# Evacuation of the input projection's last K chunk: part of the PSUM sums added into the projection tiles by accumulating DMA

A Trainium2 kernel in Tile, reviewed for correctness before it was run.

## The reference

~~~python
import jax, jax.numpy as jnp
from jax import lax
import numpy as np
D_MODEL = 2048
BATCH = 1
SEQ = 256
DEPTH = 1
D_MIX = D_MODEL
CONV_W = D_MIX // 2
CONV_GROUPS = 16
GLA_HEADS = 4
GLA_DV = D_MIX - CONV_W
HEAD_V = GLA_DV // GLA_HEADS
GLA_DK = GLA_DV // 2
HEAD_K = GLA_DK // GLA_HEADS
GATE_RANK = 16
GATE_TAU = 16
CHUNK = 64
CONV_K = 3
D_FF = 5632
EPS = 1e-6
D_IN = 3 * CONV_W + 2 * GLA_DK + 2 * GLA_DV + GATE_RANK
kernel_name = "hybrid_conv_gla_convffn_adaln"
def rmsnorm(x, w):
    x32 = x.astype(jnp.float32)
    y = x32 * lax.rsqrt(jnp.mean(x32 * x32, axis=-1, keepdims=True) + EPS)
    return (y * w.astype(jnp.float32)).astype(x.dtype)
def causal_dwconv3(u, w):
    s = u.shape[1]
    up = jnp.pad(u, ((0, 0), (CONV_K - 1, 0), (0, 0)))
    return up[:, :s] * w[0] + up[:, 1:s + 1] * w[1] + up[:, 2:] * w[2]
def gla_chunked(q, k, v, log_a):
    bsz, s, h, dk = q.shape
    dv = v.shape[-1]
    nc = s // CHUNK
    def to_chunks(t):
        return t.reshape(bsz, nc, CHUNK, h, t.shape[-1]).transpose(1, 0, 3, 2, 4).astype(jnp.float32)
    mask = jnp.tril(jnp.ones((CHUNK, CHUNK), dtype=bool))[None, None, :, :, None]
    def step(state, inp):
        qc, kc, vc, gc = inp
        b = jnp.cumsum(gc, axis=2)
        diff = b[:, :, :, None, :] - b[:, :, None, :, :]
        decay = jnp.exp(jnp.where(mask, diff, -jnp.inf))
        scores = jnp.einsum('bhid,bhjd,bhijd->bhij', qc, kc, decay)
        o = jnp.einsum('bhij,bhje->bhie', scores, vc) + jnp.einsum('bhid,bhde->bhie', qc * jnp.exp(b), state)
        b_last = b[:, :, -1:, :]
        state = jnp.exp(b_last[:, :, 0, :])[..., None] * state + jnp.einsum(
            'bhjd,bhje->bhde', kc * jnp.exp(b_last - b), vc)
        return state, o
    state0 = jnp.zeros((bsz, h, dk, dv), jnp.float32)
    _, o = lax.scan(step, state0, (to_chunks(q), to_chunks(k), to_chunks(v), to_chunks(log_a)))
    return o.transpose(1, 0, 3, 2, 4).reshape(bsz, s, h, dv)
def hybrid_mixer(h, w_in, conv_w, gate_w2, gate_b, gla_norm_w, w_out):
    bsz, s, _ = h.shape
    proj = h @ w_in
    splits = np.cumsum([CONV_W, CONV_W, CONV_W, GLA_DK, GLA_DK, GLA_DV, GLA_DV])
    cb, cc, cx, q, k, v, r, a_lr = jnp.split(proj, splits, axis=-1)
    y_conv = cb * causal_dwconv3(cc * cx, conv_w)
    log_a = jax.nn.log_sigmoid((a_lr @ gate_w2 + gate_b).astype(jnp.float32)) / GATE_TAU
    q = q.reshape(bsz, s, GLA_HEADS, HEAD_K) * (HEAD_K ** -0.5)
    k = k.reshape(bsz, s, GLA_HEADS, HEAD_K)
    v = v.reshape(bsz, s, GLA_HEADS, HEAD_V)
    log_a = log_a.reshape(bsz, s, GLA_HEADS, HEAD_K)
    o = gla_chunked(q, k, v, log_a).astype(h.dtype)
    o = rmsnorm(o, gla_norm_w) * jax.nn.silu(r.reshape(bsz, s, GLA_HEADS, HEAD_V))
    y_gla = o.reshape(bsz, s, GLA_DV)
    return jnp.concatenate([y_conv, y_gla], axis=-1) @ w_out
def conv_ffn(h, w_up, ffn_conv_w, w_down):
    u = causal_dwconv3(h @ w_up, ffn_conv_w)
    g, val = jnp.split(u, 2, axis=-1)
    return (jax.nn.silu(g) * val) @ w_down
def setup_inputs(seed: int = 0) -> dict:
    key = jax.random.key(seed)
    ks = jax.random.split(key, 20)
    n = jax.random.normal
    f = jnp.float32
    L = DEPTH
    return {
        "x": n(ks[0], (BATCH, SEQ, D_MODEL), f),
        "c": n(ks[1], (BATCH, D_MODEL), f),
        "w_mod": n(ks[2], (L, D_MODEL, 6 * D_MODEL), f) * (0.5 * D_MODEL ** -0.5),
        "b_mod": 0.01 * n(ks[3], (L, 6 * D_MODEL), f),
        "mix_pre_w": 1.0 + 0.05 * n(ks[4], (L, D_MODEL), f),
        "mix_post_w": 1.0 + 0.05 * n(ks[5], (L, D_MODEL), f),
        "w_in": n(ks[6], (L, D_MODEL, D_IN), f) * D_MODEL ** -0.5,
        "conv_w": n(ks[7], (L, CONV_K, CONV_W), f) * CONV_K ** -0.5,
        "gate_w2": n(ks[8], (L, GATE_RANK, GLA_DK), f) * GATE_RANK ** -0.5,
        "gate_b": 0.01 * n(ks[9], (L, GLA_DK), f),
        "gla_norm_w": 1.0 + 0.05 * n(ks[10], (L, HEAD_V), f),
        "w_out": n(ks[11], (L, D_MIX, D_MODEL), f) * D_MIX ** -0.5,
        "ffn_pre_w": 1.0 + 0.05 * n(ks[12], (L, D_MODEL), f),
        "ffn_post_w": 1.0 + 0.05 * n(ks[13], (L, D_MODEL), f),
        "w_up": n(ks[14], (L, D_MODEL, 2 * D_FF), f) * D_MODEL ** -0.5,
        "ffn_conv_w": n(ks[15], (L, CONV_K, 2 * D_FF), f) * CONV_K ** -0.5,
        "w_down": n(ks[16], (L, D_FF, D_MODEL), f) * D_FF ** -0.5,
    }
def reference(x, c, w_mod, b_mod, mix_pre_w, mix_post_w, w_in, conv_w, gate_w2, gate_b, gla_norm_w,
              w_out, ffn_pre_w, ffn_post_w, w_up, ffn_conv_w, w_down):
    c_act = jax.nn.silu(c)
    for l in range(DEPTH):
        mod = (c_act @ w_mod[l] + b_mod[l])[:, None, :]
        sh_m, sc_m, g_m, sh_f, sc_f, g_f = jnp.split(mod, 6, axis=-1)
        h = rmsnorm(x, mix_pre_w[l]) * (1 + sc_m) + sh_m
        y = hybrid_mixer(h, w_in[l], conv_w[l], gate_w2[l], gate_b[l], gla_norm_w[l], w_out[l])
        x = x + g_m * rmsnorm(y, mix_post_w[l])
        h = rmsnorm(x, ffn_pre_w[l]) * (1 + sc_f) + sh_f
        y = conv_ffn(h, w_up[l], ffn_conv_w[l], w_down[l])
        x = x + g_f * rmsnorm(y, ffn_post_w[l])
    return x
_drawn_inputs = setup_inputs
def setup_inputs(seed=0):
    import zlib
    import numpy as np
    out = dict(_drawn_inputs(seed))
    spreads = {}
    factors = {'b_mod': 3.431,
     'mix_post_w': 3.486,
     'gate_b': 8.0,
     'gla_norm_w': 7.809,
     'ffn_pre_w': 2.985,
     'ffn_post_w': 3.92}
    for name, (base, spread) in spreads.items():
        noise = np.random.default_rng([zlib.crc32(name.encode()), seed]).standard_normal(out[name].shape)
        drawn = base * np.exp(spread * noise) if base else spread * noise
        out[name] = __import__('jax').numpy.asarray(drawn.astype(out[name].dtype))
    for name, factor in factors.items():
        out[name] = (out[name] * factor).astype(out[name].dtype)
    return out
~~~

## The kernel before

This version passed the check below.

Parts that the change does not touch are left out, as marked.

~~~python
from contextlib import ExitStack
import concourse.bass as bass
from concourse import mybir
from concourse._compat import with_exitstack
F32 = mybir.dt.float32
F32R = mybir.dt.float32r
BF16 = mybir.dt.bfloat16
U8 = mybir.dt.uint8
AF = mybir.ActivationFunctionType
ALU = mybir.AluOpType
AX = mybir.AxisListType
P = 128
D = 2048
T = 256
KT = D // P
DFF = 5632
EPS = 1e-6
NMIX = 48
HEADS = 4
TAU = 16.0
QS = 128.0 ** -0.5
CHUNKS = (2, 4, 5, 5)
PLAIN = ()
NMASK = 6
XRE = 5
NA = 10
G0 = 3
SQ = 1
LEAD = 2
S0 = 61
R0 = 1
ORD = (5, 0, 11, 16, 1, 12, 6, 17, 2, 13, 7, 18, 3, 14, 8, 19, 4, 15, 9, 20, 10, 21)
NBIG = 20
XLD = (4, 8)
NLD = (9, 13)
GATE = (18, 19, 20, 21)
SILU = (17, 18)
CONV = (9, 12, 13, 15)
MODS = (10, 22, 32, 48, 68)
CHUNK1 = 12
BUSY_TAIL = (15, 16, 17)
F2_AT = (68, 73, 16)
FULL = (5, 9, 13)
FULL1 = ()
FULL2 = ()
NRAW = 6
NHI = 3
NLO = 3
NHF = 3
BUSY = (9, 1, 3)
WSLOT = 4
GATE1 = 4
class Unit:
    def __init__(self, prep, low, mm, fin=()):
        self.prep, self.low, self.mm, self.fin = prep, low, mm, fin
        self.early, self.pre, self.mid, self.late = [], [], [], []
        self.hold = 0
def spread(steps, units):
    places = [p for u in units for p in (u.early, u.mid)]
    for i, f in enumerate(steps):
        places[i * len(places) // len(steps)].append(f)
def drive(units):
    due = {}
    n = len(units)
    for i, u in enumerate(units):
        for f in u.early:
            f()
        if u.hold in (0, 5) and i + 2 < n:
            units[i + 2].prep()
        if u.hold in (0, 3) and i + 1 < n:
            units[i + 1].low()
        for f in u.pre:
            f()
        u.mm()
        for f in u.mid:
            f()
        if u.hold in (1, 2):
            units[i + 2].prep()
        for f in due.pop(i, ()):
            f()
        for f in u.late:
            f()
        for lag, f in enumerate(u.fin):
            due.setdefault(i + 1 + lag, []).append(f)
    for i in sorted(due):
        for f in due[i]:
            f()
@with_exitstack
def layer_kernel(ctx: ExitStack, tc, x, c, w_mod, b_mod, mix_pre_w, mix_post_w, w_in, conv_w, gate_w2, gate_b,
                 gla_norm_w, w_out, ffn_pre_w, ffn_post_w, w_up, ffn_conv_w, w_down, ident_in, masks_in, out):
    nc = tc.nc
    x, out = x[0], out[0]
    w_mod, w_in, w_out, w_up, w_down = w_mod[0], w_in[0], w_out[0], w_up[0], w_down[0]
    const = ctx.enter_context(tc.tile_pool(name="const", bufs=1))
    small = ctx.enter_context(tc.tile_pool(name="small", bufs=1))
    big = ctx.enter_context(tc.tile_pool(name="big", bufs=NBIG))
    wts = ctx.enter_context(tc.tile_pool(name="wts", bufs=2))
    dram = ctx.enter_context(tc.tile_pool(name="dram", bufs=1, space=bass.MemoryType.DRAM))
    psp = ctx.enter_context(tc.tile_pool(name="psp", bufs=8, space=bass.MemoryType.PSUM))
    uid = [0]
    def nm(s):
        uid[0] += 1
        return f"{s}_{uid[0]}"
    def slot(shape, dt=F32):
        return big.tile(shape, dt, tag="big", name=nm("big"))
    def bank(shape):
        return psp.tile(shape, F32, tag="ps", name=nm("ps"))
    def col(n, name, dt=F32):
        return const.tile([P, n], dt, tag=name, name=name)
    def raw_tile(shape):
        return wts.tile(shape, F32, tag="raw", name=nm("raw"), bufs=NRAW)
    def stt(o, a, s, b, op0=ALU.mult, op1=ALU.add):
        nc.vector.scalar_tensor_tensor(o, a, s, b, op0=op0, op1=op1)
    def high(raw, shape):
        hi = wts.tile(shape, F32R, tag="wh", name=nm("wh"), bufs=NHI)
        nc.scalar.copy(hi, raw)
        return hi
    def low(raw, hi, shape):
        lo = wts.tile(shape, F32R, tag="wl", name=nm("wl"), bufs=NLO)
        nc.vector.tensor_sub(lo, raw, hi.bitcast(F32))
        return lo
    c_sb = col(KT, "c_sb")
    nc.scalar.dma_start(c_sb, c.rearrange("b (p j) -> p (b j)", j=KT))
    c_act = col(KT, "c_act")
    nc.scalar.activation(c_act, c_sb, AF.Silu)
    eps_t = col(1, "eps_t")
    nc.vector.memset(eps_t, EPS)
    warm = col(1, "warm")
    nc.scalar.activation(warm, eps_t, AF.Sqrt)
    w_mod_v = w_mod.rearrange("(p j) (s n) -> p j s n", j=KT, s=6)
    b_mod_v = b_mod.rearrange("l (s n) -> l s n", s=6)
    def mod_steps(s0, n, a, w, nj, lag=0):
        accs, cur, rows = [], {}, []
        def use(j, r):
            stt(cur["acc"], r, c_act[:, j:j + 1], cur["acc"])
        def step(j):
            if j >= KT:
                use(*rows.pop(0))
                return
            if j == 0:
                acc = cur["acc"] = (slot([P, n, w]) if n * w <= 1024 else
                                    wts.tile([P, n, w], F32, tag="macc", name=nm("macc"), bufs=2))
                accs.extend(acc[:, s, :] for s in range(n))
                nc.gpsimd.memset(acc, 0.0)
                nc.gpsimd.dma_start(acc[0:1, :, :], b_mod_v[:, s0:s0 + n, a:a + w])
            m = nj if j < KT - nj or nj < 4 else 2
            if j % m == 0:
                cur["r"] = raw_tile([P, m, n, w])
                if m == 1:
                    nc.sync.dma_start(cur["r"][:, 0, :, :], w_mod_v[:, j, s0:s0 + n, a:a + w])
                else:
                    for s in range(n):
                        nc.sync.dma_start(cur["r"][:, :, s, :], w_mod_v[:, j:j + m, s0 + s, a:a + w])
            rows.append((j, cur["r"][:, j % m, :, :]))
            if j >= lag:
                use(*rows.pop(0))
        return accs, [lambda j=j: step(j) for j in range(KT + lag)]
    W0 = CHUNKS[0] * P
    first_acc = slot([P, 2, W0])
    first_b = slot([1, 2, W0])
# ... lines 161 to 175 left out
    ident = col(P, "ident")
    nc.gpsimd.dma_start(ident, ident_in)
    nc.gpsimd.dma_start(first_b, b_mod_v[:, 0:2, 0:W0])
    ones = col(P, "ones")
    nc.gpsimd.memset(ones, 1.0)
    ones_r = col(P, "ones_r", F32R)
    nc.vector.tensor_copy(ones_r, ones)
# ... lines 183 to 189 left out
    NSV = 58
    sv_r = const.tile([NSV, P], F32, tag="sv_r", name="sv_r")
# ... lines 192 to 199 left out
    fcw = const.tile([P, 3, 88], F32, tag="fcw", name="fcw")
    def load_fcw():
        fr = slot([88, 3, P])
        nc.gpsimd.dma_start(fr, ffn_conv_w.rearrange("l k (o p) -> (l o) k p", p=P))
        ps = bank([P, 3, 88])
        for k in range(3):
            nc.tensor.transpose(ps[:, k, :], fr[:, k, :], ident[:88, :88])
        nc.scalar.copy(fcw, ps)
    gla = {}
    alr_w = const.tile([P, KT, 16], F32, tag="alr_w", name="alr_w")
    def load_small():
        nc.gpsimd.dma_start(sv_r[0:16, :], mix_pre_w.rearrange("l (o p) -> (l o) p", p=P))
        nc.gpsimd.dma_start(sv_r[16:32, :], ffn_pre_w.rearrange("l (o p) -> (l o) p", p=P))
        nc.gpsimd.dma_start(sv_r[32:56, :], conv_w.rearrange("l k (o p) -> (l k o) p", p=P))
        nc.gpsimd.dma_start(sv_r[56:58, :], gla_norm_w.rearrange("l (o p) -> (l o) p", p=P))
    def load_gate():
        gw = gla["w"] = slot([17, 512])
        nc.gpsimd.dma_start(gw[0:16, :], gate_w2[0])
        nc.gpsimd.dma_start(gw[16:17, :], gate_b)
    def load_x(t):
        for h in range(2):
            xs[t][h] = slot([P, 1024])
            nc.sync.dma_start(xs[t][h], x[t * P:(t + 1) * P, h * 1024:(h + 1) * 1024])
    masks = const.tile([P, NMASK, P], U8, tag="masks", name="masks")
    def load_masks():
        masks_f = slot([P, NMASK, P])
        nc.gpsimd.dma_start(masks_f, masks_in)
        nc.gpsimd.tensor_copy(masks, masks_f)
    reset = col(T, "reset")
    nc.gpsimd.memset(reset, 1.0)
    for i in range(4):
        nc.gpsimd.memset(reset[:, i * 64:i * 64 + 1], 0.0)
    def split_acc(accs):
        n = len(accs)
        hi = wts.tile([P, n, 2048 // n], F32R, tag="wh", name=nm("wh"), bufs=NHI)
        lo = wts.tile([P, n, 2048 // n], F32R, tag="wl", name=nm("wl"), bufs=NLO)
        for s in range(n):
            nc.scalar.copy(hi[:, s, :], accs[s])
        for s in range(n):
            nc.vector.tensor_sub(lo[:, s, :], accs[s], hi[:, s, :].bitcast(F32))
            accs.append((hi[:, s, :], lo[:, s, :]))
    def mod_columns(accs, n, pre, tagname):
        ash = const.tile([P, 2 * n], F32, tag=tagname, name=nm("ash"))
        st = {}
        def products(tiles=None):
            r = ones if len(accs) == 2 else ones_r
            if "ps" not in st:
                st["ps"] = bank([P, 4 * n + P])
            for o in (range(2 * n) if tiles is None else tiles):
                cs = slice((o % n) * P, (o % n + 1) * P)
                terms = (accs[o // n],) if len(accs) == 2 else accs[2 + o // n]
                for j, t in enumerate(terms):
                    nc.tensor.matmul(st["ps"][:, 2 * o:2 * o + P], t[:, cs], r, start=j == 0, stop=j == len(terms) - 1)
        def columns():
            nc.vector.tensor_copy(ash[:, :n], st["ps"][:, 0:2 * n:2])
            stt(ash[:, n:], st["ps"][:, 2 * n:4 * n:2], 1.0, pre, ALU.add, ALU.mult)
        return ash, products, columns
    def mod_rows(accs, post, tiles):
        parts = []
        def load():
            parts.extend(tiles())
            for h, g in enumerate(parts):
                nc.gpsimd.dma_start(g, post[:, h * 1024:(h + 1) * 1024].rearrange("a n -> (a n)")
                                    .partition_broadcast(P))
        sums = {}
        def products(h):
            terms, r = (accs[1], ones_r) if len(accs) == 2 else ((accs[0],), ones)
            for q in range(2):
                cs = slice(h * 1024 + q * 512, h * 1024 + (q + 1) * 512)
                ps = sums[h, q] = bank([P, 512])
                for j, term in enumerate(terms):
                    nc.tensor.matmul(ps, r, term[:, cs], start=j == 0, stop=j == len(terms) - 1)
        def used(h):
            for q in range(2):
                s = slice(q * 512, (q + 1) * 512)
                nc.vector.tensor_mul(parts[h][:, s], sums[h, q], parts[h][:, s])
            gpw[h] = parts[h]
        return load, products, used
    def std_of(ss, n, name):
        s1 = small.tile([P, 1], F32, tag=name + "s", name=nm(name))
        nc.vector.tensor_reduce(s1, ss[:, :n], AX.X, ALU.add)
        r = small.tile([P, 1], F32, tag=name + "r", name=nm(name))
        nc.scalar.activation(r, s1, AF.Sqrt, bias=eps_t, scale=1.0 / D)
        return r
    def part_of(ss, n, name):
        b = small.tile([P, 1], F32, tag=name + "b", name=nm(name))
        if n > 2:
            nc.vector.tensor_reduce(b, ss[:, :n - 1], AX.X, ALU.add)
            nc.vector.tensor_scalar(b, b, 1.0 / D, EPS, op0=ALU.mult, op1=ALU.add)
        else:
            nc.vector.tensor_scalar(b, ss[:, 0:1], 1.0 / D, EPS, op0=ALU.mult, op1=ALU.add)
        return b
    def root_of(ss, n, b, name):
        r = small.tile([P, 1], F32, tag=name + "r", name=nm(name))
        nc.scalar.activation(r, ss[:, n - 1:n], AF.Sqrt, bias=b, scale=1.0 / D)
        return r
    def rstd_of(ss, n, name):
        r = std_of(ss, n, name)
        nc.vector.reciprocal(r, r)
        return r
    def warm_sqrt():
        w = small.tile([P, 1], F32, tag="warm", name=nm("warm"))
        nc.scalar.activation(w, eps_t, AF.Sqrt)
    def square_sum(src, dst):
        jk = wts.tile([P, 512], BF16, tag="junk", name=nm("junk"), bufs=1)
        nc.scalar.activation(jk[:, :src.shape[-1]], src, AF.Square, accum_out=dst)
    def norm_squares(t, name):
        ss = small.tile([P, 4], F32, tag=name + "ss", name=nm(name))
        for h in range(4):
            square_sum(xs[t][h // 2][:, (h % 2) * 512:(h % 2 + 1) * 512], ss[:, h:h + 1])
        return ss
    def turn_norm(src, kts, ps=None, ts=(0, 1)):
        ps = ps or bank([P, 2, T])
        for i, k in enumerate(kts):
            for t in ts:
                nc.tensor.transpose(ps[:, i, t * P:(t + 1) * P], src[t][k // 8][:, (k % 8) * P:(k % 8 + 1) * P], ident)
        return ps
    def modulate(ps, kts, ash, n, base, hf):
        for i, k in enumerate(kts):
            b = k - base
            nc.scalar.activation(hf[:, i, :], ps[:, i, :], AF.Identity,
                                 bias=ash[:, b:b + 1], scale=ash[:, n + b:n + b + 1])
    def act_high(kts, hf, hts):
        j, i0, m = kts[0] // 2, kts[0] % 2, len(kts)
        if j not in hts:
            hts[j] = slot([P, 2, 2, T], F32R)
        d, src = hts[j][:, i0:i0 + m, :, :], hf[:, :m, :]
        nc.scalar.copy(d[:, :, 0, :], src)
        return d, src
    def act_low(d, src):
        nc.vector.tensor_sub(d[:, :, 1, :], src, d[:, :, 0, :].bitcast(F32))
    def hf_tile():
        return wts.tile([P, 2, T], F32, tag="hf", name=nm("hf"), bufs=NHF)
    def pairs(a, b):
        res = []
        while a < b:
            e = min(b, a - a % 2 + 2)
            res.append(tuple(range(a, e)))
            a = e
        return res
    bounds = [0]
    for n in CHUNKS:
        bounds.append(bounds[-1] + n)
    names = ("cb0", "cb1", "cc0", "cc1", "cx0", "cx1", "q", "k", "v0", "v1", "r0", "r1")
    proj = {}
    alr = const.tile([17, T], F32, tag="alr", name="alr")
    nc.gpsimd.memset(alr, 1.0)
    hts, h32 = {}, {}
    hf0 = slot([P, CHUNKS[0], T])
    written, left = set(), {}
    def evac(ci, pair, ps):
        name = names[pair // 2]
        if name not in proj:
            proj[name] = slot([P, 4, T])
        dst = proj[name][:, (pair % 2) * 2:(pair % 2) * 2 + 2, :]
        if pair not in written:
            written.add(pair)
            nc.scalar.activation(dst, ps, AF.Copy, scale=QS if name == "q" else 1.0)
        elif name == "q":
            stt(dst, ps, QS, dst)
        else:
            nc.vector.tensor_add(dst, dst, ps)
    def modulate_chunk(ci, ash, early=None):
        k0, k1 = bounds[ci], bounds[ci + 1]
        kept = []
        def at_once():
            n = CHUNKS[0]
            for kts in pairs(k0, k1):
                ps, hf = early.pop(0), hf0[:, kts[0]:kts[-1] + 1, :]
                d = hts[kts[0] // 2] = slot([P, 2, 2, T], F32R)
                ab = [(ash[:, n + k:n + k + 1], ash[:, k:k + 1]) for k in kts]
                for i, (a, b) in enumerate(ab):
                    nc.scalar.activation(d[:, i, 0, :], ps[:, i, :], AF.Identity, bias=b, scale=a)
                for i, (a, b) in enumerate(ab):
                    nc.vector.tensor_scalar(hf[:, i, :], ps[:, i, :], a, b, op0=ALU.mult, op1=ALU.add)
                    h32.setdefault(ci, {})[kts[i]] = hf[:, i, :]
                act_low(d, hf)
                kept.append((kts, hf, None))
        def first():
            if early:
                at_once()
                return
            for kts in pairs(k0, k1):
                ps = turn_norm(xs, kts)
                hf = hf_tile()
                modulate(ps, kts, ash, CHUNKS[ci], k0, hf)
                for i, k in enumerate(kts):
                    h32.setdefault(ci, {})[k] = hf[:, i, :]
                kept.append((kts, hf, act_high(kts, hf, hts)))
        def second():
            for kts, hf, parts in kept:
                if parts:
                    act_low(*parts)
                for i, k in enumerate(kts):
                    gate_terms.append((k, hf[:, i, :]))
        return first, second
    gate_terms, gate_ps = [], []
    def gate_products():
        ps = bank([P, T])
        for i, (k, h) in enumerate(gate_terms):
            nc.tensor.matmul(ps[:16, :], alr_w[:, k, :], h, start=i == 0, stop=i == len(gate_terms) - 1)
        gate_ps.append((ps, gate_terms[0][0] == 0))
        gate_terms.clear()
    def gate_sum():
        ps, is_first = gate_ps.pop(0)
        if is_first:
            nc.vector.tensor_copy(alr[:16, :], ps[:16, :])
        else:
            nc.vector.tensor_add(alr[:16, :], alr[:16, :], ps[:16, :])
    def in_units(ci):
        k0, n = bounds[ci], CHUNKS[ci]
        if ci == 0:
            groups = [tuple(range(g, g + 4)) for g in list(range(0, 24, 4)) + list(range(44, 20, -4))]
        elif ci == 1:
            groups = [tuple(range(g, g + 4)) for g in list(range(24, 48, 4)) + list(range(0, 24, 4))]
        elif ci == 2:
            groups = [tuple(range(g, g + 3)) for g in list(range(21, -1, -3)) + list(range(45, 23, -3))]
        else:
            groups = [tuple(range(g, g + 3)) for g in (24, 27, 30, 33)] + [(36, 37), (38, 39)]
            for o, m in ((0, 3), (3, 3), (6, 2)):
                groups += [tuple(range(g + o, g + o + m)) for g in (8, 16, 0)]
            groups += [(40, 41, 42), (43, 44, 45), (46, 47)]
        keep = ((12, 13, 14, 15), (8, 9, 10, 11), (12, 13, 14), ())[ci]
        banks, done, begun, more = {}, {}, {}, {}
        def unit(tiles, plain, by_parts=False):
            m = len(tiles)
            cur = {}
            def prep():
                r = slot([P, n, m * P]) if ci == 0 and tiles[0] < 4 * WSLOT else raw_tile([P, n, m * P])
                nc.sync.dma_start(r, w_in[k0 * P:(k0 + n) * P, tiles[0] * P:(tiles[-1] + 1) * P]
                                  .rearrange("(k p) n -> p k n", p=P))
                cur["w"] = (r,) if plain else (high(r, [P, n, m * P]),)
                cur["r"] = r
            def lows():
                if not plain:
                    cur["w"] += (low(cur["r"], cur["w"][0], [P, n, m * P]),)
            def mm():
                w = cur["w"]
                for o, nt in enumerate(tiles):
                    if nt // 2 not in banks:
                        more[nt // 2] = nt // 2 in left
                        banks[nt // 2] = left.pop(nt // 2) if more[nt // 2] else bank([P, 2, T])
                if by_parts:
                    for j, (wi, xl) in enumerate(((0, 0), (1, 0), (0, 1))):
                        for kk in range(n):
                            for o, nt in enumerate(tiles):
                                nc.tensor.matmul(banks[nt // 2][:, nt % 2, :], w[wi][:, kk, o * P:(o + 1) * P],
                                                 hts[(k0 + kk) // 2][:, (k0 + kk) % 2, xl, :],
                                                 start=(j == 0 and kk == 0 and nt % 2 == 0),
                                                 stop=(j == 2 and kk == n - 1 and nt % 2 == 1))
                    return
                for o, nt in enumerate(tiles):
                    ps = banks[nt // 2][:, nt % 2, :]
                    cs = slice(o * P, (o + 1) * P)
                    for kk in range(n):
                        k = k0 + kk
                        st = kk == 0 and not begun.get(nt // 2) and not more[nt // 2]
                        sp = kk == n - 1 and begun.get(nt // 2) == 1 and nt // 2 not in keep
                        if plain:
                            nc.tensor.matmul(ps, w[0][:, kk, cs], h32[ci][k], start=st, stop=sp)
                        else:
                            ht = hts[k // 2]
                            nc.tensor.matmul(ps, w[0][:, kk, cs], ht[:, k % 2, 0, :], start=st, stop=False)
                            nc.tensor.matmul(ps, w[0][:, kk, cs], ht[:, k % 2, 1, :], start=False, stop=False)
                            nc.tensor.matmul(ps, w[1][:, kk, cs], ht[:, k % 2, 0, :], start=False, stop=sp)
                    begun[nt // 2] = begun.get(nt // 2, 0) + 1
                    if begun[nt // 2] == 2 and nt // 2 in keep:
                        left[nt // 2] = banks[nt // 2]
            def fin():
                for p in dict.fromkeys(nt // 2 for nt in tiles):
                    done[p] = done.get(p, 0) + sum(nt // 2 == p for nt in tiles)
                    if done[p] == 2 and p not in keep:
                        evac(ci, p, banks[p])
            return Unit(prep, lows, mm, [fin])
        return [unit(g, i in (PLAIN, FULL1, FULL2, FULL)[ci], ci == 0 and i == 0) for i, g in enumerate(groups)]
    mts = {}
    def conv_pair(i):
        s = slice((i % 2) * 2, (i % 2) * 2 + 2)
        def first():
            cb, cc, cx = (proj[n + str(i // 2)][:, s, :] for n in ("cb", "cc", "cx"))
            nc.vector.tensor_mul(cc, cc, cx)
            for j in range(2):
                nc.scalar.activation(cx[:, j, :], cc[:, j, :], AF.Copy, scale=conv_c(2, 2 * i + j))
        def second():
            cb, cc, cx = (proj[n + str(i // 2)][:, s, :] for n in ("cb", "cc", "cx"))
            for tap, d in ((1, 1), (0, 2)):
                for j in range(2):
                    stt(cx[:, j, d:], cc[:, j, :T - d], conv_c(tap, 2 * i + j), cx[:, j, d:])
            nc.vector.tensor_mul(cb, cb, cx)
            mts[i] = slot([P, 2, 2, T], F32R)
            nc.scalar.copy(mts[i][:, :, 0, :], cb)
        def third():
            cb = proj["cb" + str(i // 2)][:, s, :]
# ... lines 493 to 520 left out
    def gla_gate4():
        b, (qb, kb) = gla["b"], gla["qk"]
        for h in range(HEADS):
            nc.vector.tensor_tensor_scan(b[:, h, :], reset, kb[:, h, :], 0.0, ALU.mult, ALU.add)
    def gla_v(t):
        v = gla.setdefault("v", {})
        v[t] = slot([P, 1024])
        for g in range(2):
            ps = bank([P, 4, P])
            for i in range(4):
                nc.tensor.transpose(ps[:, i, :], proj[f"v{g}"][:, i, t * P:(t + 1) * P], ident)
            nc.scalar.copy(v[t][:, g * 512:(g + 1) * 512], ps)
    def gla_s():
        sa = slot([P, 2, HEADS, P])
        gla["s"] = [sa[:, 0, :, :], slot([P, HEADS, P]), sa[:, 1, :, :]]
        nc.gpsimd.memset(sa, 0.0)
    def gla_scores(kb, qb, jt, it):
        ps = bank([P, HEADS, P])
# ... lines 539 to 544 left out
    def gla_level(lv):
# ... lines 546 to 549 left out
        def diff():
# ... lines 551 to 553 left out
            if lv < 6:
                v3 = lambda a: flat(a).rearrange("p (n m) -> p n m", m=2 * w)
                r = halves(b, w)[:, :, 0, w - 1:w].to_broadcast([P, 512 // w, 2 * w])
                nc.vector.tensor_sub(v3(kq), v3(b), r)
            elif lv == 6:
                bl, kl = halves(b, w), halves(kq, w)
                r = bl[:, :, 0, w - 1:w].to_broadcast([P, 8, w])
# ... lines 561 to 567 left out
        def decay():
            b, kq, q, k = tensors()
            if lv == 0:
                r = halves(b, 1)
                nc.vector.tensor_sub(halves(kq, 1)[:, :, 1, :], r[:, :, 1, :], r[:, :, 0, :])
                nc.scalar.activation(halves(kq, 1)[:, :, 1, :], halves(kq, 1)[:, :, 1, :], AF.Exp, scale=1.0 / TAU)
            elif lv < 6:
                nc.scalar.activation(halves(kq, w)[:, :, 0, :], halves(kq, w)[:, :, 0, :], AF.Exp, scale=-1.0 / TAU)
                nc.scalar.activation(halves(kq, w)[:, :, 1, :], halves(kq, w)[:, :, 1, :], AF.Exp, scale=1.0 / TAU)
            elif lv == 6:
                kl = halves(kq, w)[:, :, 0, :]
                nc.scalar.activation(kl, kl, AF.Exp, scale=-1.0 / TAU)
# ... lines 580 to 584 left out
        def mult():
            b, kq, q, k = tensors()
            for a, i in ((k, 0), (q, 1)):
                if lv == 0 and i == 0:
                    continue
                d = halves(kq, w)[:, :, i, :]
                nc.vector.tensor_mul(d, d, halves(a, w)[:, :, i, :])
        def products():
            b, kq, q, k = tensors()
            if lv == -1:
                pss.extend(gla_scores(k, q, t, t) for t in range(2))
            elif lv == 7:
                pss.append(gla_scores(kq, kq, 0, 1))
            else:
                pss.extend(gla_scores(k if lv == 0 else kq, kq, t, t) for t in range(2))
        def put():
            s = gla["s"]
            if lv == 7:
                nc.scalar.copy(s[1], pss[0])
                return
            for t, ps in enumerate(pss):
                if lv >= 4:
                    for j0 in range(0, P, 2 * w):
                        nc.scalar.copy(s[2 * t][j0:j0 + w, :, j0 + w:j0 + 2 * w], ps[j0:j0 + w, :, j0 + w:j0 + 2 * w])
                else:
                    nc.vector.copy_predicated(s[2 * t], mask_of(lv + 1), ps)
        return diff, decay, mult, products, put
    def gla_out():
        st = {}
        def outputs():
            v, s = gla["v"], gla["s"]
            st["ss"] = small.tile([P, 2 * HEADS], F32, tag="gss", name="gss")
# ... lines 617 to 629 left out
        def norms():
# ... lines 631 to 634 left out
            rs = small.tile([P, 2 * HEADS], F32, tag="grs", name="grs")
# ... lines 636 to 652 left out
        def gate(e2):
# ... lines 654 to 656 left out
            mts[4 + e2] = slot([P, 2, 2, T], F32R)
            nc.scalar.copy(mts[4 + e2][:, :, 0, :], r)
        def gate_low(e2):
            r = proj[f"r{e2 // 2}"][:, (e2 % 2) * 2:(e2 % 2) * 2 + 2, :]
# ... lines 661 to 664 left out
    ssy = [small.tile([P, 4], F32, tag=f"ssy{t}", name=f"ssy{t}") for t in range(2)]
# ... lines 666 to 718 left out
    def ffn_stages(og, mode, pss):
# ... lines 720 to 722 left out
        def taps(o0):
            for tap, d in ((1, 1), (0, 2)):
                for o in range(o0, o0 + 2):
                    stt(st["c"][:, o, d:], st["u"][o][:, :T - d], fcw[:, tap, ch + o:ch + o + 1], st["c"][:, o, d:])
        def summed(dst):
            for o in range(4):
                nc.scalar.copy(dst[:, o, :], pss[o][:, 1, :])
            for o in range(4):
                nc.vector.tensor_add(dst[:, o, :], dst[:, o, :], pss[o][:, 0, :])
        def first():
            if mode == "part":
# ... lines 734 to 765 left out
    def up_units(og, ks, mode):
        c0 = og * 512 if og < 11 else DFF + (og - 11) * 512
        pss = []
        def unit(k0):
# ... lines 770 to 777 left out
            def mm():
                wh, wl = cur["w"]
                banks()
                first, last = k0 == ks[0], k0 + 4 > ks[-1]
                apart = k0 == 0 and og == 0
                if apart:
                    for i in range(3):
                        for kk in range(2):
                            for o in range(4):
                                w, xl, half = ((wh, 0, 0), (wl, 0, 1), (wh, 1, 1))[i]
                                nc.tensor.matmul(pss[o][:, half, :], w[:, kk, o * P:(o + 1) * P],
                                                 h2[0][:, kk, xl, :], start=(kk == 0 and i == 0), stop=False)
                for o in range(4):
                    for kk in range(2 * apart, 4):
                        k = k0 + kk
                        cs = slice(o * P, (o + 1) * P)
                        nc.tensor.matmul(pss[o], wh[:, kk, cs], h2[k // 2][:, k % 2, :, :],
                                         start=(first and kk == 0), stop=False)
                        nc.tensor.matmul(pss[o][:, 1, :], wl[:, kk, cs], h2[k // 2][:, k % 2, 0, :],
                                         start=False, stop=(last and kk == 3))
            def banks():
                if not pss:
# ... lines 800 to 805 left out
    NK = DFF // P
    LASTK = 3
    down = {"ps": {}}
    gts = {}
    def finish_row(t, r):
        nc.vector.reciprocal(r, r)
        for q in range(4):
            s = slice((q % 2) * 512, (q % 2 + 1) * 512)
            if q == 0:
                nc.scalar.activation(zs[t][0][:, s], zs[t][0][:, s], AF.Copy, scale=r)
                nc.gpsimd.tensor_add(xs[t][0][:, s], xs[t][0][:, s], zs[t][0][:, s])
            else:
                ps = down["ps"][t, q]
# ... lines 819 to 822 left out
    def down_unit(k):
        cur = {}
        def prep():
# ... lines 826 to 831 left out
            else:
                down[k] = ([], [])
                for h in range(2):
                    hi = slot([P, 1, 1024], F32R)
                    nc.scalar.copy(hi, r3[:, :, h * 1024:(h + 1) * 1024])
                    down[k][0].append(hi)
            if k % 2 == 0:
                gts[k // 2] = slot([P, 2, 2, T], F32R)
                nc.scalar.copy(gts[k // 2][:, :, 0, :], gs[k // 4][:, k % 4:k % 4 + 2, :])
        def lows():
            if k < NK - LASTK:
# ... lines 843 to 851 left out
        def mm():
            if k < NK - LASTK:
                down[k] = cur["w"]
                todo = {0: [(0, 0)], 1: [(1, 0), (0, 1), (1, 1)]}.get(k, [(k, 0), (k, 1)])
                for kk, t in todo:
                    for n in range(4):
                        if kk == 0:
                            down["ps"][t, n] = bank([P, 512])
                        dense(down["ps"][t, n], gts[kk // 2], kk % 2, t, down[kk], 0,
                              slice(n * 512, (n + 1) * 512), kk == 0, False)
            elif k == NK - 1:
                for t in range(2):
                    for n in range(4):
# ... lines 865 to 891 left out
    load_small()
    chunks = [in_units(ci) for ci in range(len(CHUNKS))]
    e = CHUNKS[0] * P
    rs = {}
    def halves_squared(t):
        ss, jk = small.tile([P, 4], F32, tag=f"n1{t}ss", name=nm("ss")), slot([P, 1024])
# ... lines 898 to 908 left out
    for j in range(KT):
# ... lines 910 to 917 left out
        if j - 1 in NLD:
            norm_rows(NLD.index(j - 1))
    early = [turn_norm(xs, kts, None, (0,)) for kts in pairs(0, CHUNKS[0])]
    keep_busy(BUSY[0])
    for kts, ps in zip(pairs(0, CHUNKS[0]), early):
        turn_norm(xs, kts, ps, (1,))
    keep_busy(BUSY[1])
    ash, products, columns = mod_columns([first_acc[:, i, :] for i in range(2)], CHUNKS[0], pre_c[:, :CHUNKS[0]], "ash0")
    products()
    keep_busy(BUSY[2])
# ... lines 928 to 941 left out
    for c in chunks:
        ends.append((ends[-1] if ends else 0) + len(c))
    at, seconds = 0, []
    for ci in range(1, len(CHUNKS)):
        n, us = CHUNKS[ci], chunks[ci - 1]
        st = {}
        st["accs"], steps = mod_steps(0, 2, bounds[ci] * P, n * P, 2 if n <= 4 else 1, 1)
        spread(steps, allin[CHUNK1 if ci == 2 else at:MODS[ci - 1]])
        at = MODS[ci - 1]
        def cols(ci=ci, n=n, st=st):
            st["ash"], products, st["columns"] = mod_columns(st["accs"], n, pre_c[:, bounds[ci]:bounds[ci + 1]], f"ash{ci}")
            products()
        def mod0(ci=ci, st=st):
            st["columns"]()
            st["m"] = modulate_chunk(ci, st["ash"])
            st["m"][0]()
        us[-LEAD].early.append(cols)
        us[-LEAD].late.append(mod0)
        seconds.append((us[-LEAD + 1].late, lambda st=st: st["m"][1]()))
        seconds.append((us[-LEAD + 1].late if ci > 1 else chunks[1][GATE1].mid, gate_products))
        seconds.append((chunks[ci][0 if ci > 1 else GATE1 + 1].mid, gate_sum))
    tail = chunks[-1] + owait
    gacc, gsteps = mod_steps(2, 1, 0, 2048, 1)
# ... lines 965 to 971 left out
    f1, fsteps = mod_steps(3, 2, 0, 1024, 1)
    spread(fsteps, [u for i, u in enumerate(allin) if MODS[3] <= i < MODS[4] and i - ends[2] not in BUSY_TAIL])
    for place, f in seconds:
        place.append(f)
# ... lines 976 to 1000 left out
    GO = G0 + len(levels) + 3
# ... lines 1002 to 1020 left out
    A = [0, 11, 1, 12, 2, 13, 3, 14, 4, 15, 5, 16, 6, 17][:NA]
# ... lines 1022 to 1027 left out
    def second_norm():
# ... lines 1029 to 1031 left out
        sums = [small.tile([P, 4], F32, tag=f"n2{t}ss", name=f"n2{t}ss") for t in range(2)]
# ... lines 1033 to 1093 left out
    def put_away():
        late = small.tile([P, 1], F32, tag="late", name="late")
        nc.gpsimd.tensor_copy(late, st_f["d", 1][:, 0:1])
        for t in range(2):
            for h in range(2):
                if h:
                    scale_part(t, st_f["r"][t])
                away[t, h] = dram.tile([P, 1024], F32, tag=f"away{t}{h}", name=f"away{t}{h}")
                nc.gpsimd.dma_start(away[t, h], xs[t][h])
    def fetch():
        for t in range(2):
            for h in range(2):
                xs[t][h] = slot([P, 1024])
                nc.gpsimd.dma_start(xs[t][h], away[t, h])
    def scale_part(t, r):
        hx[t][1] = slot([P, 1024])
# ... lines 1110 to 1113 left out
    def used(i, j):
        k, ps = i * 8 + j * 2, st_f[i, j] if i else st_f["ps"][j]
        hf = hf_tile()
        if i == 0 and j == 0:
            d = h2[0] = slot([P, 2, 2, T], F32R)
            ash = st_f[0]
# ... lines 1120 to 1122 left out
            for e, (a, b) in enumerate(ab):
                nc.vector.tensor_scalar(hf[:, e, :], ps[:, e, :], a, b, op0=ALU.mult, op1=ALU.add)
            act_low(d, hf)
        else:
# ... lines 1127 to 1168 left out
    def rows2():
        g = wts.tile([P, 2048], F32, tag="macc", name="gpw2", bufs=2)
# ... lines 1171 to 1180 left out
_INS = ['x', 'c', 'w_mod', 'b_mod', 'mix_pre_w', 'mix_post_w', 'w_in', 'conv_w', 'gate_w2', 'gate_b', 'gla_norm_w',
        'w_out', 'ffn_pre_w', 'ffn_post_w', 'w_up', 'ffn_conv_w', 'w_down']
_OUTS = [((1, 256, 2048), 'float32')]
# ... lines 1184 to 1194 left out
def build(nc, tc_args=None, arrays=None):
    import concourse.tile as _tile
    args = []
    for name, a in arrays.items():
        args.append(nc.dram_tensor(f"in_{name}_dram", a.shape, mybir.dt.from_np(a.dtype), kind="ExternalInput").ap())
    for i, (shape, dtype) in enumerate(_OUTS):
        args.append(nc.dram_tensor(f"out_{i}_dram", shape, getattr(mybir.dt, dtype), kind="ExternalOutput").ap())
# ... lines 1202 to 1215 left out
~~~

## The change

In the last chunk of the input projection, the sums for `cc`, `cx` and `v` no longer go through a VectorE add that reads PSUM. ScalarE copies the bank into an SBUF staging tile, and a GpSimd-issued DMA with `accum_op=ALU.add` adds that tile into the projection tile. This takes twelve `[P, 2, T]` adds off VectorE where the GLA and convolution work begins. Staging reuses the existing `hf` tag, so no new SBUF is reserved.

~~~diff
--- before.py
+++ after.py
@@ -38,8 +38,9 @@
 CONV = (9, 12, 13, 15)
 MODS = (10, 22, 32, 48, 68)
 CHUNK1 = 12
 BUSY_TAIL = (15, 16, 17)
+BY_DMA = ("cc", "cx", "v")
 F2_AT = (68, 73, 16)
 FULL = (5, 9, 13)
 FULL1 = ()
 FULL2 = ()
@@ -356,8 +357,12 @@
             written.add(pair)
             nc.scalar.activation(dst, ps, AF.Copy, scale=QS if name == "q" else 1.0)
         elif name == "q":
             stt(dst, ps, QS, dst)
+        elif ci == len(CHUNKS) - 1 and name[:-1] in BY_DMA:
+            away_sum = hf_tile()
+            nc.scalar.copy(away_sum, ps)
+            nc.gpsimd.dma_start(dst, away_sum, accum_op=ALU.add)
         else:
             nc.vector.tensor_add(dst, dst, ps)
     def modulate_chunk(ci, ash, early=None):
         k0, k1 = bounds[ci], bounds[ci + 1]
~~~

## The check

The check is the build for the chip, then a run in the instruction-level simulator with its race detector on. The run must end, and the outputs must be finite and agree with the reference within bounds. The ways it can end:

A. it passes
B. a data race: two accesses to the same memory (SBUF, PSUM or DRAM) that nothing orders, a PSUM bank conflict among them
C. a semaphore race: a wait that different increments can meet, or an increment or clear that is not ordered with a wait and can change what the wait sees
D. deadlock or hang: instructions wait on each other for ever, whether the build finds the cycle, the simulator stops, or the run times out
E. NaN or inf turns up in an output or on the way
F. wrong values: finite, but they differ from the reference by more than the check allows
G. a read of memory that was never written or still holds another tile's data, or an access out of bounds
H. the build refuses the kernel: no space, an operand or instruction that the hardware rules do not allow, or a check of the builder such as low-precision accumulation
I. the chip stops the program with an error

## The review, before the run

**Selection.** `name[:-1] in BY_DMA` matches cc0/1, cx0/1 and v0/1. "k" becomes an empty string and "r0" becomes "r", so neither matches. The new branch therefore covers pairs 4–11 and 16–19, twelve in all, and only at `ci == 3`. Every one is already in `written`: `keep` carries pairs 8–11 from chunk 1 into chunk 2, and they were first written in chunk 0. The DMA always adds onto initialised data.

**Shapes and dtype.** `hf_tile()` is `[P, 2, T]` F32, and so are `ps` and `dst`. There is no cast and no element is named twice. Accumulation is issued from GpSimd, which the Trainium skill's page "DMA: Bandwidth & Descriptors" gives as the only path that supports it. Safe.

**Ordering on `dst`.** The DMA is a tracked write of `dst`. It waits for the chunk 2 add, and `conv_pair` and `gla_v` wait for it. Different pairs use disjoint slices. No race is visible.

**PSUM access.** ScalarE reads the bank after the pair's last matmul, and the DMA touches only SBUF. Safe.

**Numerics.** This is still one fp32 add per element. Safe.

**Staging slots.** This place deserves the least trust. The `hf` tag has `NHF = 3` slots.
- `modulate_chunk(3)` takes one tile per entry of `pairs(11, 16)`, which is (11,), (12,13), (14,15). That is exactly three tiles.
- They are not short-lived. `h32.setdefault(ci, {})[k] = hf[:, i, :]` keeps them, and plain units read them with `nc.tensor.matmul(ps, w[0][:, kk, cs], h32[ci][k], ...)` over all five k.
- For chunk 3 the plain units are `FULL = (5, 9, 13)`. All three slots stay occupied until unit 13's matmuls have run.

The first `away_sum` is requested long before that. The groups of chunk 3 up to unit 13 are:
- units 0–3: tiles 24–35, three at a time
- unit 4: (36,37); unit 5: (38,39)
- unit 6: (8,9,10); unit 7: (16,17,18); unit 8: (0,1,2)
- unit 9: (11,12,13); unit 10: (19,20,21); unit 11: (3,4,5)
- unit 12: (14,15); unit 13: (22,23)

Pair 16 (tiles 32, 33) is complete at unit 3 and its `fin` falls due after unit 4. Its `nc.scalar.copy(away_sum, ps)` needs a fourth `hf` slot, so it cannot start until unit 13 is done.

**Can unit 13 run without that evacuation?** Count the banks against `psp` with `bufs=8`.
- The q and k pairs 12–15 do drain, because they do not use the new branch.
- Units 2–5 open pairs 16, 17, 18 and 19. Unit 6 opens 4 and 5. Unit 7 opens 8 and 9.
- Those are eight banks. All belong to `BY_DMA` names, and none can be emptied before an `hf` slot frees.
- Unit 8 asks for a ninth bank, for pair 0, and none is left.
- Unit 13 itself needs a new bank for pair 11 (tiles 22, 23). Tiles of tag "ps" are first written in code order, so it cannot overtake unit 8.
- Other bank users, such as the GLA steps, only make the shortage worse.

The cycle is closed: the copy of pair 16 waits for an `hf` slot, the slot waits for unit 13, unit 13 waits for a bank, and the bank waits for the copy of pair 16. Reordering other ready work cannot break it. Before the change the VectorE add needed no staging tile, so banks drained whatever the `hf` tiles were doing.

A slot deadlock is found when the kernel is scheduled, so the simulator is never reached. What remains is mainly that the builder rejects the accumulating DMA while tracing it.

A 2%, B 1%, C 1%, D 91%, E 0.5%, F 1%, G 1%, H 2%, I 0.5%

Forecast: D

## The result

The version deadlocked.

~~~text
DeadlockException: Deadlock detected!
Tile hf_346_2789 (needed by I-2790, InstTensorCopy from kernel.py::363) is waiting for a slot of tag 'hf' of pool 'wts' (bufs=3); all of that tag's slots are held by hf_304_2420, hf_306_2428, hf_309_2438.
Tile raw_380_3015 (needed by I-3016, InstDMACopy from kernel.py::434) is waiting for a slot of tag 'raw' of pool 'wts' (bufs=6); all of that tag's slots are held by raw_351_2810, raw_356_2834, raw_359_2849, raw_365_2910, raw_368_2925, raw_377_3000.
If the tiles on a line above must be live at the same time, raise bufs= for their tag or give some of them another tag.
  line 1217, in kernel: build(nc, None, arrays)
  line 1207, in build: with _tile.TileContext(nc, **(tc_args or {})) as tc:
~~~

## The repair

A later version passed the same check. Against the failing version:

~~~diff
--- before.py
+++ after.py
@@ -35,19 +35,19 @@
 NLD = (9, 13)
 GATE = (18, 19, 20, 21)
 SILU = (17, 18)
 CONV = (9, 12, 13, 15)
 MODS = (10, 22, 32, 48, 68)
 CHUNK1 = 12
 BUSY_TAIL = (15, 16, 17)
 BY_DMA = ("cc", "cx", "v")
 F2_AT = (68, 73, 16)
-FULL = (5, 9, 13)
+FULL = ()
 FULL1 = ()
 FULL2 = ()
 NRAW = 6
 NHI = 3
 NLO = 3
 NHF = 3
 BUSY = (9, 1, 3)
 WSLOT = 4
 GATE1 = 4
~~~

## Why

**The lines.** The new branch makes `evac` take a staging tile: `away_sum = hf_tile()`, then `nc.scalar.copy(away_sum, ps)`. Counting from the diff's hunk header, that copy is line 363, the line the message gives for I-2790.

The tag has `NHF = 3` slots. `modulate_chunk(3)` takes one tile for each entry of `pairs(11, 16)`: (11,), (12, 13) and (14, 15).

**The holders counted out.** The first number in such a name comes from `nm`, one counter shared by every tile that is named through it.
- For (11,), `turn_norm` takes a bank name and then `hf_tile()` takes its own. `hts[5]` already exists from k = 10, so no further name is drawn.
- For (12, 13) a bank, an hf tile and `hts[6]` follow; for (14, 15) the same with `hts[7]`.
- If the first hf tile is 304, the next two must be 306 and 309. The message lists hf_304, hf_306 and hf_309, so these are chunk 3's three tiles.

**Code order.** The three tiles are written first, near the end of chunk 2's units. The waiter hf_346 comes next: pair 16 is complete with unit 3, and its `fin` falls due after unit 4. The holders' last readers come after that. `FULL = (5, 9, 13)` makes unit 13 plain, and it reads `h32[ci][k]` for k = 11 to 15.

So the copy waits for an hf slot, and all three slots wait for matmuls that stand later in the code.

**Why unit 13 does not run first.** At least two limits stand in the way.
- Banks: the stuck pairs 16, 17, 18, 19, 4, 5, 8 and 9 would fill all eight once unit 7's matmuls ran. This is arithmetic from the code; the message lists no waiter of tag `ps`, so it does not show that the run got that far.
- Weights: the message shows raw_380 waiting for one of six `raw` slots. By the same count its line 434 is the `nc.sync.dma_start(r, w_in...` in `in_units`. All six raw holders carry higher numbers than the stuck copy, so loads later in the code went ahead until that tag ran out too.

**The repair.** `FULL = ()` is its only change. No unit of chunk 3 is plain, so none reads `h32[3]`. The hf tiles' remaining readers in the printed code are `act_high`, `act_low` and the gate products. All of these are placed in the last two units of chunk 2, before the first `away_sum`. Every holder's last reader now precedes the waiter, and the slots come free.

This cures the cycle and does not merely silence the check. `BY_DMA`, `NHF` and the accumulating DMA are unchanged, and the later version passed with them, so the DMA was not the fault. The price is that units 5, 9 and 13 now take the split path, which adds a ScalarE copy (`high`) and a VectorE subtraction (`low`) of each unit's weights. No timing is shown.

A fourth hf slot or a tag of its own for the staging tile should also break the cycle, at 2 KiB per partition per slot; not run, and free SBUF is not shown.

**Not settled.** The message does not say what kept each of the six raw tiles held: it may have been a missing bank, a missing `wh` or `wl` slot, work that did not pass the stuck copy, or something else. It also does not show whether a shorter `FULL`, such as one with only unit 5, would have built.

## On a chip

The build stops, so no program reaches a chip and nothing runs wrongly there. The objection is still about a real cycle: the Trainium skill's page "Debugging Trainium Hangs" names an unsatisfiable set of dependencies or waits as a cause of kernel hangs, and with three `hf` slots, eight banks and the tiles of each tag first written in code order, these waits have no order that works.

## The review in hindsight

The forecast was right. The deciding step was to follow the reused tag back to its other owner: "They are not short-lived", together with the `FULL` units that read `h32[ci][k]` for all of chunk 3. Placing the first `away_sum` after unit 4 and the last reader at unit 13 agrees with the first line of the message, in which that copy waits and three `hf` tiles hold all the slots.

The closing link was argued through PSUM alone: "Unit 8 asks for a ninth bank, for pair 0, and none is left." That count follows from the code, but the message names no `ps` tile. Its second line is about tag `raw`, which the review never counted. Each chunk 3 `prep` takes `raw_tile([P, n, m * P])` out of `NRAW = 6`, and `mod_steps` draws on the same tag. Counting it could have shown a second limit on how far the code could run ahead of the stuck copy.

## What to carry to other kernels

When a change borrows an existing tag for a new tile, list every tile of that tag that is live there and find its last reader in code order. If the slots are full and a last reader stands after the borrower, ask whether that reader can run first, and count the slots it needs of every other tag (PSUM banks and weight tiles here). A tile that a Python dictionary passes to later units may live much longer than the function that made it, and an optional path that reads it can decide whether the kernel builds.
